# A change to a kernel

A Trainium2 kernel in Tile. Each change is traced through the code before it is run; then its result is given, and at the end why.

## The inputs

From the reference program:

~~~python
D_MODEL = 1024
BATCH = 1
SEQ = 512
DEPTH = 1
HEAD_DIM = 64
SB_HEADS = 8
DIL_PAIRS = ((128, 1), (512, 4), (2048, 16))
DIL_HEADS_PER_GROUP = 4
DIL_HEADS = DIL_HEADS_PER_GROUP * len(DIL_PAIRS)
SB_WIDTH = SB_HEADS * HEAD_DIM
DIL_WIDTH = DIL_HEADS * HEAD_DIM
DIL_OUT_WIDTH = DIL_HEADS_PER_GROUP * HEAD_DIM
IN_WIDTH = 3 * SB_WIDTH + 3 * DIL_WIDTH + 2 * D_MODEL
D_FF = ((8 * D_MODEL + 3 * 256 - 1) // (3 * 256)) * 256
Q_BLOCK = 128
RMS_EPS = 1e-6
ALIBI_MAX_BIAS = 8.0
SPLITS = tuple(int(c) for c in np.cumsum([SB_WIDTH, SB_WIDTH, SB_WIDTH, DIL_WIDTH, DIL_WIDTH, DIL_WIDTH, D_MODEL]))
kernel_name = "hybrid_stickbreak_dilated_gated"
_drawn_inputs = setup_inputs
def setup_inputs(seed: int = 0) -> dict:
    key = jax.random.key(seed)
    ks = jax.random.split(key, 11)
    f32 = jnp.float32
    def nrm(k, shape, fan_in):
        return jax.random.normal(k, shape, f32) * (fan_in ** -0.5)
    return {
        "x": jax.random.normal(ks[0], (BATCH, SEQ, D_MODEL), f32),
        "norm_mix_g": 1.0 + 0.01 * jax.random.normal(ks[1], (DEPTH, D_MODEL), f32),
        "w_in": nrm(ks[2], (DEPTH, D_MODEL, IN_WIDTH), D_MODEL),
        "w_sb_up": nrm(ks[3], (DEPTH, SB_WIDTH, D_MODEL), SB_WIDTH),
        "w_dil_up": nrm(ks[4], (DEPTH, DIL_OUT_WIDTH, D_MODEL), DIL_OUT_WIDTH),
        "w_out": nrm(ks[5], (DEPTH, D_MODEL, D_MODEL), D_MODEL),
        "norm_ffn_g": 1.0 + 0.01 * jax.random.normal(ks[6], (DEPTH, D_MODEL), f32),
        "w_ffn_in": nrm(ks[7], (DEPTH, D_MODEL, 2 * D_FF), D_MODEL),
        "w_ffn_out": nrm(ks[8], (DEPTH, D_FF, D_MODEL), D_FF),
        "norm_final_g": 1.0 + 0.01 * jax.random.normal(ks[9], (D_MODEL,), f32),
    }
def setup_inputs(seed=0):
    import zlib
    import numpy as np
    out = dict(_drawn_inputs(seed))
    spreads = {}
    factors = {'norm_mix_g': 8.0, 'norm_ffn_g': 7.821, 'norm_final_g': 5.701}
    for name, (base, spread) in spreads.items():
        noise = np.random.default_rng([zlib.crc32(name.encode()), seed]).standard_normal(out[name].shape)
        drawn = base * np.exp(spread * noise) if base else spread * noise
        out[name] = __import__('jax').numpy.asarray(drawn.astype(out[name].dtype))
    for name, factor in factors.items():
        out[name] = (out[name] * factor).astype(out[name].dtype)
    return out
~~~

## The kernel

This version passes the check below.

~~~python
import math
from contextlib import ExitStack, nullcontext
import concourse.bass as bass
import concourse.bass_isa as bass_isa
import concourse.tile as tile
from concourse import mybir
from concourse._compat import with_exitstack
from concourse.masks import make_identity
F32 = mybir.dt.float32
F32R = mybir.dt.float32r
BF16 = mybir.dt.bfloat16
AF = mybir.ActivationFunctionType
ALU = mybir.AluOpType
P = 128
S = 512
D = 1024
KD = D // P
DFF = 2816
KF = DFF // P
EPS = 1e-6
NEG = -(2.0 ** 100)
NOSYNC = mybir.DependencyInfo(mybir.DependencyClass.NoSync, mybir.DependencyReason.SCHED_ONLY)
BANKS = {"proj": 2, "att": 5, "o": 1}
RAW, NT, NR, NQ, NS = 3, 13, 8, 16, 8
@with_exitstack
def trunk_kernel(ctx, tc, xT, gains, w_in, w_up, w_o, w_f, w_d, bias, out):
    nc = tc.nc
    V, A, G, T = nc.vector, nc.scalar, nc.gpsimd, nc.tensor
    cp = ctx.enter_context(tc.tile_pool(name="cp", bufs=1))
    wp = ctx.enter_context(tc.tile_pool(name="wp", bufs=3))
    xp = ctx.enter_context(tc.tile_pool(name="xp", bufs=1))
    pp = ctx.enter_context(tc.tile_pool(name="pp", bufs=2, space=bass.MemoryType.PSUM))
    def bank(tag, name):
        return pp.tile([P, S], F32, tag=tag, name=name, bufs=BANKS[tag])
    warm = cp.tile([P, P], BF16)
    V.memset(warm, 0.0)
    pw = bank("o", "warm")
    for _ in range(9):
        T.matmul(pw, warm, warm.unsqueeze(1).to_broadcast([P, 4, P]), start=True, stop=True)
    A.preload_act_table_set("natural_log_exp_and_others")
    chunks = []
    def add_chunks(ap, n, per):
        for i in range(n):
            chunks.append((ap[i], per))
    add_chunks(w_in, 46, 1024)
    add_chunks(w_up, 8, 768)
    add_chunks(w_o, 8, 1024)
    add_chunks(w_f, 44, 1024)
    for f in range(KD):
        for o, n in ((0, 1024), (1024, 1024), (2048, 768)):
            chunks.append((w_d[f][:, o:o + n], n))
    raws, parts = {}, {}
    state = {"dma": 0, "split": 0}
    def dma_chunk(i):
        ap, n = chunks[i]
        r = wp.tile([P, 1024], F32, tag="raw", name=f"raw{i}", bufs=RAW)
        nc.sync.dma_start(out=r[:, :n], in_=ap)
        raws[i] = r
    def split_chunk(i):
        n = chunks[i][1]
        r = raws.pop(i)
        hi = wp.tile([P, 1024], F32R, tag="whi", name=f"whi{i}")
        lo = wp.tile([P, 1024], F32R, tag="wlo", name=f"wlo{i}")
        A.copy(hi[:, :n], r[:, :n])
        V.tensor_tensor(out=lo[:, :n], in0=r[:, :n], in1=hi[:, :n].bitcast(F32), op=ALU.subtract)
        parts[i] = (hi, lo)
    def weights(i, ahead=2):
        with tc.high_priority() if i > 4 else nullcontext():
            while state["split"] <= min(i + ahead, len(chunks) - 1):
                j = state["split"]
                while state["dma"] <= min(j + 2, len(chunks) - 1):
                    dma_chunk(state["dma"])
                    state["dma"] += 1
                split_chunk(j)
                state["split"] += 1
        return parts[i]
    def mm3(ps, shi, slo, mhi, mlo, first, last):
        T.matmul(ps, shi, mhi, start=first, stop=False)
        T.matmul(ps, shi, mlo, start=False, stop=False)
        T.matmul(ps, slo, mhi, start=False, stop=last)
    def split_to(hi, lo, src):
        A.copy(hi, src)
        V.tensor_tensor(out=lo, in0=src, in1=hi.bitcast(F32), op=ALU.subtract)
    xs, xh, xl = [], [], []
    sqp = ctx.enter_context(tc.tile_pool(name="sqp", bufs=2))
    gt = cp.tile([P, 24], F32)
    nc.gpsimd.dma_start(out=gt, in_=gains)
    def norm_split(k, x, gcol, hi, lo):
        g = gt[:, gcol + k:gcol + k + 1]
        i = A.mul(hi, x, g)
        V.scalar_tensor_tensor(out=lo, in0=x, scalar=g, in1=hi.bitcast(F32), op0=ALU.mult, op1=ALU.subtract)
        return i
    def norm_square(k, x, acc, name, after=None):
        sq = acc if k == 0 else sqp.tile([P, S], F32, tag="sq", name=f"sq{name}_{k}")
        i = A.activation(sq, x, AF.Square)
        if after is not None:
            tc.add_manual_dep(i.ins, after.ins.name, NOSYNC, reason="issue order")
        if k:
            G.tensor_tensor(out=acc, in0=acc, in1=sq, op=ALU.add)
    attp = tc.tile_pool(name="attp", bufs=1)
    ap_ = attp.__enter__()
    acc1 = cp.tile([P, S], F32, tag="acc", name="acc1")
    for i in range(2):
        raws[i] = wp.tile([P, 1024], F32, tag="raw", name=f"raw{i}", bufs=RAW)
        parts[i] = tuple(wp.tile([P, 1024], F32R, tag=f"w{t}", name=f"w{t}{i}") for t in ("hi", "lo"))
    state.update(dma=2, split=2)
    for k in range(KD):
        if k % 2 == 0:
            cs = slice(k * P, (k + 2) * P)
            for i in range(2):
                nc.sync.dma_start(out=raws[i][:, cs], in_=w_in[i][:, cs])
                if i == 0:
                    x = ap_.tile([P, S], F32, tag="t", name=f"x{k}", bufs=NT)
                    nc.sync.dma_start(out=x, in_=xT[k])
                    xs.append(x)
        else:
            x = ap_.tile([P, S], F32, tag="t", name=f"x{k}", bufs=NT)
            nc.sync.dma_start(out=x, in_=xT[k])
            xs.append(x)
    for k in range(KD):
        cs = slice(k * P, (k + 2) * P)
        if k % 2 == 0:
            split_to(parts[0][0][:, cs], parts[0][1][:, cs], raws[0][:, cs])
        hi = xp.tile([P, S], F32R, tag=f"xh{k}", name=f"xh{k}")
        lo = xp.tile([P, S], F32R, tag=f"xl{k}", name=f"xl{k}")
        last_split = norm_split(k, xs[k], 0, hi, lo)
        if k % 2 == 0:
            split_to(parts[1][0][:, cs], parts[1][1][:, cs], raws[1][:, cs])
        xh.append(hi)
        xl.append(lo)
    for k in range(KD):
        norm_square(k, xs[k], acc1, "1", last_split)
    ident = cp.tile([P, P], F32)
    make_identity(nc, ident)
    idb = cp.tile([P, P], BF16)
    V.tensor_copy(idb, ident)
    ones = cp.tile([P, P], F32)
    G.memset(ones, 1.0)
    mh = cp.tile([P, 8], F32)
    G.memset(mh, -0.5)
    tri0 = ap_.tile([P, S], F32, tag="t", name="tri0", bufs=NT)[:, :P]
    G.memset(tri0, -1.0)
    G.affine_select(out=tri0, in_=tri0, pattern=[[-1, P]], compare_op=ALU.is_ge, fill=0.0, base=0, channel_multiplier=1)
    tri = cp.tile([P, P], F32R)
    V.tensor_copy(tri, tri0)
    mask0 = ap_.tile([P, S], F32, tag="t", name="mask0", bufs=NT)[:, :2 * P].rearrange("p (a b) -> p a b", a=2)
    G.memset(mask0, NEG)
    G.affine_select(out=mask0, in_=mask0, pattern=[[0, 2], [-1, P]], compare_op=ALU.is_ge, fill=0.0, base=0, channel_multiplier=1)
    mask = cp.tile([P, 2, P], BF16)
    V.tensor_copy(mask, mask0)
    def blk(t, kind, c):
        if kind == 0:
            return t[:, c * P:(c + 1) * P]
        return t.rearrange("p (i c) -> p c i", c=4)[:, c, :]
    def row_factors(acc, sq, n, name):
        ps = bank("o" if name in "12" else "att", f"ss{name}")
        for t in (acc, sq):
            for j in range(n if t is not None else 0):
                T.matmul(ps[:, j:j + 1], blk(t, j // 4, j % 4), ones[:, 0:1], start=t is acc and j == 0,
                         stop=t is sq or sq is None, skip_group_check=True)
        ms = cp.tile([P, 8], F32, tag="ms", name=f"ms{name}")
        i = V.tensor_scalar(out=ms[:, :n], in0=ps[:, :n], scalar1=1.0 / D, scalar2=EPS, op0=ALU.mult, op1=ALU.add)
        r = cp.tile([P, 8], F32, tag="r", name=f"r{name}")
        G.tensor_tensor(out=r[:, :n], in0=ms[:, :n], in1=mh[:, :n], op=ALU.pow)
        return r, i
    def broadcast_rows(r, c0, n, name):
        dg = sqp.tile([P, S], F32, tag="sq", name=f"dg{name}")
        for c in range(n):
            d = dg[:, c * P:(c + 1) * P]
            if c % 2:
                A.mul(d, ident, r[:, c:c + 1])
            else:
                V.tensor_scalar_mul(d, ident, r[:, c:c + 1])
        ps = bank("o" if name in "12" else "att", f"rb{name}")
        T.matmul(ps[:, :n * P], ones, dg[:, :n * P], start=True, stop=True)
        return ps
    with tc.high_priority():
        r1, _ = row_factors(acc1, None, 8, "1")
        rbp = broadcast_rows(r1, 0, 4, "1")
        rb = cp.tile([P, S], F32, tag="rb", name="rb1")
        V.tensor_copy(rb, rbp)
    ci = [0]
    def next_weights(ahead=2):
        w = weights(ci[0], ahead)
        ci[0] += 1
        return w
    def product(ps, mh_, ml_, w, nk, first=True, last=True, k0=0):
        hi, lo = w
        for k in range(nk):
            cs = slice(k * P, (k + 1) * P)
            mm3(ps, hi[:, cs], lo[:, cs], mh_[k0 + k], ml_[k0 + k], first and k == 0, last and k == nk - 1)
    def proj_feature(name, scale=None, ps=None, blocks=False):
        if ps is None:
            ps = bank("proj", f"pj{name}")
            product(ps, xh, xl, next_weights(), KD)
        o = ap_.tile([P, S], F32, tag="qk", name=name, bufs=NQ)
        view = (lambda t, out=False: t.rearrange("p (c i) -> p i c" if out else "p (i c) -> p i c", c=4)) if blocks else (lambda t, out=False: t)
        with tc.high_priority():
            if scale is None:
                V.tensor_tensor(out=view(o, True), in0=view(ps), in1=view(rb), op=ALU.mult)
            else:
                V.scalar_tensor_tensor(out=view(o, True), in0=view(ps), scalar=scale, in1=view(rb), op0=ALU.mult, op1=ALU.mult)
        return o
    def proj_token(name, kind, wide):
        v = ap_.tile([P, 4, wide], F32, tag=name, name=name)
        nk = 1024 // wide
        if wide == 512:
            banks = [bank("att", f"pv{name}{c}") for c in range(4)]
            order = [(j, c) for j in range(KD // nk) for c in range(4)]
            w = {}
        else:
            w = {0: next_weights(), 1: next_weights(1)}
            order = [(j, c) for c in range(4) for j in range(KD // nk)]
            banks = {}
        for j, c in order:
            if j not in w:
                w[j] = next_weights()
            if c not in banks if wide != 512 else False:
                banks[c] = bank("proj", f"pv{name}{c}")
            ps = banks[c][:, :wide]
            whi, wlo = w[j]
            for i in range(nk):
                k = j * nk + i
                cs = slice(i * wide, (i + 1) * wide)
                mm3(ps, blk(xh[k], kind, c), blk(xl[k], kind, c), whi[:, cs], wlo[:, cs], k == 0, k == KD - 1)
            if j == KD // nk - 1:
                with tc.high_priority():
                    A.mul(v[:, c, :], ps, r1[:, 4 * kind + c:4 * kind + c + 1])
        return v
    def tt(name):
        return ap_.tile([P, S], F32, tag="t", name=name, bufs=NT)
    def rt(name):
        return ap_.tile([P, S], F32R, tag="rr", name=name, bufs=NR)
    def stack(name):
        return ap_.tile([P, S], F32R, tag="st", name=name, bufs=NS)
    o_hi, o_lo = [], []
    def split_out(name, src):
        if name[0] == "s":
            hi = ap_.tile([P, S], F32R, tag=f"oh{name}", name=f"oh{name}")
            lo = ap_.tile([P, S], F32R, tag=f"ol{name}", name=f"ol{name}")
        else:
            hi, lo = stack(f"oh{name}"), stack(f"ol{name}")
        split_to(hi, lo, src)
        o_hi.append(hi)
        o_lo.append(lo)
    def sb_pair(n, q, k, v, hb):
        hs = [slice(0, 64), slice(64, 128)]
        ks, qa, qb = [], [], []
        for h in range(2):
            ks.append(stack(f"ks{n}{h}"))
            qa.append(stack(f"qa{n}{h}"))
            qb.append(stack(f"qb{n}{h}"))
            A.copy(ks[h][hs[0]], k[hs[h]])
            V.tensor_tensor(out=ks[h][hs[1]], in0=k[hs[h]], in1=ks[h][hs[0]].bitcast(F32), op=ALU.subtract)
            for r in hs:
                A.copy(qa[h][r], q[hs[h]])
                V.tensor_tensor(out=qb[h][r], in0=q[hs[h]], in1=qa[h][r].bitcast(F32), op=ALU.subtract)
        def score(ps, o, h, a, start):
            ps = ps[:, o:o + S - a * P]
            if a < 3:
                T.matmul(ps, ks[h][:, a * P:(a + 1) * P], qa[h][:, a * P:], start=start, stop=False, skip_group_check=True)
                T.matmul(ps, ks[h][:, a * P:(a + 1) * P], qb[h][:, a * P:], start=False, stop=False, skip_group_check=True)
            else:
                T.matmul(ps, k[hs[h], a * P:], q[hs[h], a * P:], start=start, stop=False, skip_group_check=True)
        def scores(name, parts, masked):
            ps = bank("att", f"z{n}{name}")
            for i, (h, a, o) in enumerate(parts):
                score(ps, o, h, a, i == 0)
            T.matmul(ps.rearrange("p (a b) -> p a b", b=P)[:, masked, :], idb, mask[:, :len(parts)], start=False, stop=False, skip_group_check=True)
            return ps
        def breaks(name, ps):
            t = tt(f"t{n}{name}")
            A.activation(t, ps, AF.Abs)
            A.activation(t, t, AF.Exp, scale=-1.0)
            A.activation(t, t, AF.Ln, bias=1.0)
            V.scalar_tensor_tensor(out=t, in0=ps, scalar=0.0, in1=t, op0=ALU.max, op1=ALU.add)
            hi, lo = rt(f"h{n}{name}"), rt(f"l{n}{name}")
            split_to(hi, lo, t)
            T.matmul(ps, tri, hi, start=False, stop=False, skip_group_check=True)
            T.matmul(ps, tri, lo, start=False, stop=True, skip_group_check=True)
            return ps, t
        def total(name, t):
            r = tt(f"r{n}{name}")
            G.partition_all_reduce(r, t, P, bass_isa.ReduceOp.add)
            return r
        def later(ps, t, cs, r):
            V.tensor_tensor(out=t[:, cs], in0=ps[:, cs], in1=r, op=ALU.subtract)
            A.activation(t[:, cs], t[:, cs], AF.Exp)
        def plain(ps, t, cols):
            v = lambda y: y.rearrange("p (a b) -> p a b", b=P)[:, cols, :]
            A.activation(v(t), v(ps), AF.Exp)
        z13 = [scores(f"x{h}", [(h, 1, 0), (h, 3, 384)], slice(0, 4, 3)) for h in range(2)]
        z2 = scores("y", [(0, 2, 0), (1, 2, 256)], slice(0, 4, 2))
        b13 = [breaks(f"x{h}", z13[h]) for h in range(2)]
        b2 = breaks("y", z2)
        r13 = [total(f"x{h}", b13[h][1]) for h in range(2)]
        r2 = total("y", b2[1])
        plain(*b2, slice(0, 4, 2))
        for h in range(2):
            o = 256 * h
            later(*b2, slice(o + 128, o + 256), r13[h][:, 384:512])
            G.tensor_tensor(out=r2[:, o + 128:o + 256], in0=r2[:, o + 128:o + 256], in1=r13[h][:, 384:512], op=ALU.add)
            plain(*b13[h], slice(0, 4, 3))
            later(*b13[h], slice(128, 384), r2[:, o:o + 256])
            G.tensor_tensor(out=r13[h][:, 128:384], in0=r13[h][:, 128:384], in1=r2[:, o:o + 256], op=ALU.add)
        z0 = [scores(f"z{h}", [(h, 0, 0)], slice(0, 1)) for h in range(2)]
        b0 = [breaks(f"z{h}", z0[h]) for h in range(2)]
        for h in range(2):
            plain(*b0[h], slice(0, 1))
            later(*b0[h], slice(128, 512), r13[h][:, 0:384])
        po = bank("o", f"o{n}")
        for a in range(4):
            for h in range(2):
                if a == 0:
                    m = b0[h][1]
                elif a == 1:
                    m = b13[h][1][:, 0:384]
                elif a == 2:
                    m = b2[1][:, 256 * h:256 * h + 256]
                else:
                    m = b13[h][1][:, 384:512]
                c = (hb + h) * 64
                T.matmul(po[hs[h], a * P:], v[:, a, c:c + 64], m, start=a == 0, stop=a == 3, skip_group_check=True)
        split_out(f"s{n}", po)
    def by_token(t):
        return t.rearrange("p (c i) -> p i c", c=4)
    def by_block(t):
        return t.rearrange("p (i c) -> p i c", c=4)
    def dil_pair(n, q, k, v):
        hs = [slice(0, 64), slice(64, 128)]
        cb = [slice(c * P, (c + 1) * P) for c in range(4)]
        tl = [[], []]
        for g in range(4):
            ps = [bank("att", f"d{n}{h}{g}") for h in range(2)]
            gq = g % 3
            for c in range(1 if g == 3 else 0, 4):
                for h in range(2):
                    T.matmul(ps[h][:, cb[c]], k[gq][hs[h], cb[c - 1 if g == 3 else c]], q[gq][hs[h], cb[c]], start=True, stop=True)
            for h in range(2):
                t = tt(f"p{n}{h}{g}")
                c0 = 1 if g == 3 else 0
                vt = lambda y: y[:, c0 * P:].rearrange("p (c i) -> p c i", i=P)
                V.tensor_tensor(out=vt(t), in0=vt(ps[h]), in1=bt[:, 2 * n + h, g, :].unsqueeze(1).to_broadcast([P, 4 - c0, P]), op=ALU.add)
                tl[h].append(t)
        sums = []
        for h in range(2):
            t0, t1, t2, t3 = tl[h]
            m = tt(f"m{n}{h}")
            mb = tt(f"mb{n}{h}")
            V.tensor_tensor(out=mb, in0=t1, in1=t2, op=ALU.max)
            V.tensor_tensor(out=by_block(m), in0=by_block(t0), in1=by_token(mb), op=ALU.max)
            V.tensor_tensor(out=m[:, P:], in0=m[:, P:], in1=t3[:, P:], op=ALU.max)
            G.partition_all_reduce(mb, m, P, bass_isa.ReduceOp.max)
            for g, t in enumerate(tl[h]):
                if g in (1, 2):
                    V.tensor_tensor(out=by_token(t), in0=by_token(t), in1=by_block(mb), op=ALU.subtract)
                    A.activation(t, t, AF.Exp)
                else:
                    s = slice(P if g == 3 else 0, S)
                    V.tensor_tensor(out=t[:, s], in0=t[:, s], in1=mb[:, s], op=ALU.subtract)
                    A.activation(t[:, s], t[:, s], AF.Exp)
            G.tensor_tensor(out=m, in0=t1, in1=t2, op=ALU.add)
            G.tensor_tensor(out=by_block(mb), in0=by_block(t0), in1=by_token(m), op=ALU.add)
            G.tensor_tensor(out=mb[:, P:], in0=mb[:, P:], in1=t3[:, P:], op=ALU.add)
            sums.append(mb)
        pn = [bank("o", f"n{n}"), bank("att", f"nb{n}")]
        for g in (1, 2, 0, 3):
            o = pn[g in (1, 2)]
            for c in range(1 if g == 3 else 0, 4):
                for h in range(2):
                    cl = (2 * n + h) * 64
                    T.matmul(o[hs[h], cb[c]], v[g % 3][:, c - 1 if g == 3 else c, cl:cl + 64], tl[h][g][:, cb[c]],
                             start=g < 2 and c == 0, stop=g > 1 and c == 3, skip_group_check=True)
        pl = bank("att", f"dl{n}")
        for h in range(2):
            T.matmul(pl[hs[h]], ones[:, :64], sums[h], start=True, stop=True)
        rl = tt(f"rl{n}")
        nb = tt(f"ns{n}")
        A.copy(nb, pn[1])
        V.reciprocal(rl, pl)
        nt = tt(f"nt{n}")
        V.tensor_tensor(out=by_block(nt), in0=by_block(pn[0]), in1=by_token(nb), op=ALU.add)
        V.tensor_tensor(out=rl, in0=nt, in1=rl, op=ALU.mult)
        split_out(f"d{n}", rl)
    vs = None
    for n in range(4):
        first = [None, None]
        if n == 0:
            first = [bank("proj", f"first{i}") for i in range(2)]
            w = [next_weights(1 - i) for i in range(2)]
            for j in range(KD):
                for i in range(2):
                    cs = slice(j * P, (j + 1) * P)
                    mm3(first[i], w[i][0][:, cs], w[i][1][:, cs], xh[j], xl[j], j == 0, j == KD - 1)
        q = proj_feature(f"sq{n}", 0.125, first[0])
        k = proj_feature(f"sk{n}", None, first[1])
        if n == 0:
            vs = proj_token("vs", 0, 512)
        sb_pair(n, q, k, vs, 2 * n)
    bt = ap_.tile([P, 4, 512], F32, tag="vs", name="bt").rearrange("p a (b c) -> p a b c", b=4)
    nc.gpsimd.dma_start(out=bt.rearrange("p a b c -> p (a b c)"), in_=bias)
    qd, kd, vd = [], [], []
    for g in range(3):
        qd.append([proj_feature(f"dq{g}{i}", 0.125, blocks=g > 0) for i in range(2)])
        kd.append([proj_feature(f"dk{g}{i}", blocks=g > 0) for i in range(2)])
        if g == 0:
            vd.append(proj_token("vd0", 0, 256))
    v12 = proj_token("vd12", 1, 512)
    vd += [v12[:, :, 0:256], v12[:, :, 256:512]]
    for n in range(2):
        dil_pair(n, [t[n] for t in qd], [t[n] for t in kd], vd)
    gs, gd = [], []
    for f in range(KD):
        gs.append(proj_feature(f"gs{f}"))
        gd.append(proj_feature(f"gd{f}"))
    mhi, mlo = [], []
    for f in range(KD):
        whi, wlo = next_weights()
        p1 = bank("att", f"us{f}")
        product(p1, o_hi, o_lo, (whi, wlo), 4)
        p2 = bank("att", f"ud{f}")
        product(p2, o_hi, o_lo, (whi[:, 512:], wlo[:, 512:]), 2, k0=4)
        A.activation(gs[f], gs[f], AF.Sigmoid)
        A.activation(gd[f], gd[f], AF.Sigmoid)
        V.tensor_tensor(out=gs[f], in0=p1, in1=gs[f], op=ALU.mult)
        V.tensor_tensor(out=gd[f], in0=p2, in1=gd[f], op=ALU.mult)
        V.tensor_tensor(out=gs[f], in0=gs[f], in1=gd[f], op=ALU.add)
        hi = xp.tile([P, S], F32R, tag=f"xh{f}", name=f"mh{f}")
        lo = xp.tile([P, S], F32R, tag=f"xl{f}", name=f"ml{f}")
        split_to(hi, lo, gs[f])
        mhi.append(hi)
        mlo.append(lo)
    attp.__exit__(None, None, None)
    fp = ctx.enter_context(tc.tile_pool(name="fp", bufs=1))
    x2, uh, ul = [], [], []
    acc2 = cp.tile([P, S], F32, tag="acc", name="acc2")
    xall = fp.tile([P, KD, S], F32)
    for f in range(KD):
        x = xall[:, f, :]
        nc.gpsimd.dma_start(out=x, in_=xT[f])
        ps = bank("proj", f"po{f}")
        product(ps, mhi, mlo, next_weights(), KD)
        V.tensor_tensor(out=x, in0=ps, in1=x, op=ALU.add)
        hi = fp.tile([P, S], F32R, tag=f"uh{f}", name=f"uh{f}")
        lo = fp.tile([P, S], F32R, tag=f"ul{f}", name=f"ul{f}")
        norm_split(f, x, 8, hi, lo)
        norm_square(f, x, acc2, "2")
        x2.append(x)
        uh.append(hi)
        ul.append(lo)
    with tc.high_priority():
        r2, _ = row_factors(acc2, None, 4, "2")
        rbp2 = broadcast_rows(r2, 0, 4, "2")
        rb2 = cp.tile([P, S], F32, tag="rb", name="rb2")
        V.tensor_copy(rb2, rbp2)
    hh, hl = [], []
    for i in range(KF):
        pg = bank("att", f"pg{i}")
        product(pg, uh, ul, next_weights(), KD)
        pu = bank("att", f"pu{i}")
        product(pu, uh, ul, next_weights(), KD)
        a = fp.tile([P, S], F32, tag="fa", name=f"fa{i}", bufs=2)
        b = fp.tile([P, S], F32, tag="fb", name=f"fb{i}", bufs=2)
        V.tensor_tensor(out=a, in0=pg, in1=rb2, op=ALU.mult)
        A.activation(a, a, AF.Silu)
        V.tensor_tensor(out=b, in0=pu, in1=rb2, op=ALU.mult)
        V.tensor_tensor(out=a, in0=a, in1=b, op=ALU.mult)
        if i < KD:
            hi = xp.tile([P, S], F32R, tag=f"xh{i}", name=f"hh{i}")
            lo = xp.tile([P, S], F32R, tag=f"xl{i}", name=f"hl{i}")
        else:
            hi = fp.tile([P, S], F32R, tag=f"hh{i}", name=f"hh{i}")
            lo = fp.tile([P, S], F32R, tag=f"hl{i}", name=f"hl{i}")
        split_to(hi, lo, a)
        hh.append(hi)
        hl.append(lo)
    acc3 = cp.tile([P, S], F32, tag="acc", name="acc3")
    def finish_block(f, ps, cs):
        x = x2[f][:, cs]
        added = V.tensor_tensor(out=x, in0=ps[:, cs], in1=x, op=ALU.add)
        if f < KD - 1:
            sq = acc3 if f == 0 else sqp.tile([P, S], F32, tag="sq", name=f"sq3_{f}")
            A.activation(sq, x, AF.Square)
            if f:
                G.tensor_tensor(out=acc3, in0=acc3, in1=sq, op=ALU.add)
        else:
            A.activation(lsq[:, cs], x, AF.Square)
        A.mul(x, x, gt[:, 16 + f:17 + f])
        return added
    for f in range(KD - 1):
        ps = bank("proj", f"pd{f}")
        for j, nk in ((0, 8), (8, 8), (16, 6)):
            product(ps, hh, hl, next_weights(), nk, j == 0, j == 16, k0=j)
        finish_block(f, ps, slice(0, S))
    ws = [next_weights(2 - j) for j in range(3)]
    lsq = sqp.tile([P, S], F32, tag="sq", name="lsq")
    hs = S // 2
    def scale_rows(cs, rb3, rs3, parts, after=()):
        for i, (eng, f, n) in enumerate(parts):
            y = xall[:, f:f + n, cs]
            if eng is G:
                for j in range(n):
                    G.tensor_tensor(out=y[:, j], in0=y[:, j], in1=rs3, op=ALU.mult)
                continue
            op = V.tensor_tensor(out=y, in0=y, in1=rb3[:, :hs].unsqueeze(1).to_broadcast([P, n, hs]), op=ALU.mult)
            if after:
                tc.add_manual_dep(op.ins, after[min(i // 2, len(after) - 1)].ins.name, NOSYNC, reason="issue order")
        for _, f, n in parts:
            nc.sync.dma_start(out=out[f:f + n, :, cs].rearrange("f p t -> p f t"), in_=xall[:, f:f + n, cs])
    pending = None
    for half in range(2):
        cs = slice(half * hs, (half + 1) * hs)
        ps = bank("proj", f"pd7{half}")
        for w, j, nk in zip(ws, (0, 8, 16), (8, 8, 6)):
            product(ps[:, cs], [t[:, cs] for t in hh], [t[:, cs] for t in hl], w, nk, j == 0, j == 16, k0=j)
        added = finish_block(KD - 1, ps, cs)
        if half:
            pw = bank("proj", "warm2")
            for _ in range(4):
                T.matmul(pw, warm, warm.unsqueeze(1).to_broadcast([P, 4, P]), start=True, stop=True)
        r3, ms3 = row_factors(acc3[:, cs], lsq[:, cs], 2, f"3{half}")
        rb3 = broadcast_rows(r3, 0, 2, f"3{half}")
        rs3 = sqp.tile([P, S], F32, tag="sq", name=f"rs3{half}")[:, :hs]
        A.copy(rs3, rb3[:, :hs])
        if half:
            scale_rows(*pending, [(V, 0, 2), (V, 2, 2), (V, 4, 2), (G, 6, 2)], after=(added, ms3))
            scale_rows(cs, rb3, rs3, [(V, 0, 1), (V, 1, 2), (V, 3, 2), (G, 6, 2), (V, 5, 1)])
        pending = (cs, rb3, rs3)
def _layout(inputs, np):
    def feature(w, cols):
        k = w.shape[0] // P
        return w[:, cols].reshape(k, P, P).transpose(1, 0, 2).reshape(P, k * P)
    def token(w, wide):
        n = D * wide // (P * 1024)
        return list(w.reshape(n, D // (P * n), P, wide).transpose(0, 2, 1, 3).reshape(n, P, 1024))
    def fb(c0, i):
        return slice(c0 + i * P, c0 + (i + 1) * P)
    w = inputs["w_in"][0]
    ch = []
    for n in range(4):
        ch.append(feature(w, fb(0, n)))
        ch.append(feature(w, fb(512, n)))
        if n == 0:
            ch += token(w[:, 1024:1536], 512)
    for g in range(3):
        ch += [feature(w, fb(1536, 2 * g + i)) for i in range(2)]
        ch += [feature(w, fb(2304, 2 * g + i)) for i in range(2)]
        if g == 0:
            ch += token(w[:, 3072:3328], 256)
    ch += token(w[:, 3328:3840], 512)
    for f in range(KD):
        ch.append(feature(w, fb(3840, f)))
        ch.append(feature(w, fb(4864, f)))
    wf, wd = inputs["w_ffn_in"][0], inputs["w_ffn_out"][0]
    fch = []
    for i in range(KF):
        fch.append(feature(wf, fb(0, i)))
        fch.append(feature(wf, fb(DFF, i)))
    up = [np.concatenate([feature(inputs["w_sb_up"][0], fb(0, f)), feature(inputs["w_dil_up"][0], fb(0, f))], axis=1) for f in range(KD)]
    gains = [inputs[n].reshape(KD, P).transpose(1, 0) for n in ("norm_mix_g", "norm_ffn_g", "norm_final_g")]
    return {
        "in_xT_dram": inputs["x"][0].transpose(1, 0).reshape(KD, P, S),
        "in_gains_dram": np.concatenate(gains, axis=1),
        "in_w_in_dram": np.stack(ch),
        "in_w_up_dram": np.stack(up),
        "in_w_out_dram": np.stack([feature(inputs["w_out"][0], fb(0, f)) for f in range(KD)]),
        "in_w_ffn_in_dram": np.stack(fch),
        "in_w_ffn_out_dram": np.stack([feature(wd, fb(0, f)) for f in range(KD)]),
    }
def _alibi(np):
    slopes = np.exp2(-8.0 * np.arange(1, 13, dtype=np.float32) / np.float32(12)).astype(np.float32)
    kk, qq = np.arange(P)[:, None], np.arange(P)[None, :]
    t = np.zeros((P, 4, 4, P), np.float32)
    for h in range(4):
        same = (kk % 4) == (qq % 4)
        cases = [
            (slopes[h], qq - kk, qq >= kk, 1),
            (slopes[4 + h], qq - kk, qq >= kk, 4),
            (slopes[8 + h], qq // 4 - kk // 4, same & (qq >= kk), 16),
            (slopes[h], P + qq - kk, kk >= qq, 1),
        ]
        for g, (sl, dist, ok, dil) in enumerate(cases):
            t[:, h, g, :] = np.where(ok, -(sl * (dist * dil).astype(np.float32)), np.float32(-1e30))
    return t.reshape(P, 16 * P)
def kernel(**inputs):
    import numpy as np
    import concourse.bacc as bacc
    from concourse.bass_utils import run_bass_kernel_spmd
    inputs = {n: np.asarray(a) for n, a in inputs.items()}
    arrays = {n: np.ascontiguousarray(a) for n, a in _layout(inputs, np).items()}
    arrays["in_bias_dram"] = _alibi(np)
    nc = bacc.Bacc("TRN2", target_bir_lowering=False, num_devices=1)
    args = [nc.dram_tensor(n, a.shape, mybir.dt.from_np(a.dtype), kind="ExternalInput").ap() for n, a in arrays.items()]
    args.append(nc.dram_tensor("out_0_dram", (KD, P, S), F32, kind="ExternalOutput").ap())
    with tile.TileContext(nc, schedule_with_timeline_sim=True) as tc:
        trunk_kernel(tc, *args)
    r = run_bass_kernel_spmd(nc, [arrays], core_ids=[0])
    got = r.results[0]["out_0_dram"]
    return np.ascontiguousarray(got.reshape(D, S).transpose(1, 0)).reshape(1, S, D)
~~~

## The check

Each version is built for the chip and then run in the instruction-level simulator with its race detector on. The run must end, and the outputs must be finite and agree with the reference within bounds. A version can fail by a data race, a semaphore race, a deadlock, NaN or inf, wrong values, a read of memory that it has not written, or a refusal by the build. The simulator fills memory that was never written with NaN and refuses most reads of bytes that still belong to an earlier tile. Tile gives a tile its slot at its first write; tiles of one tag take their slots in the order in which the code first writes them, while other ready work may be reordered; a deadlock over slots is found when the kernel is built.

## Change 1, to the kernel above

~~~diff
--- before.py
+++ after.py
@@ -21,7 +21,7 @@
 NEG = -(2.0 ** 100)
 NOSYNC = mybir.DependencyInfo(mybir.DependencyClass.NoSync, mybir.DependencyReason.SCHED_ONLY)
 BANKS = {"proj": 2, "att": 5, "o": 1}
-RAW, NT, NR, NQ, NS = 3, 13, 8, 16, 8
+RAW, NT, NR, NQ, NS = 3, 14, 10, 16, 4
 @with_exitstack
 def trunk_kernel(ctx, tc, xT, gains, w_in, w_up, w_o, w_f, w_d, bias, out):
     nc = tc.nc
@@ -143,6 +143,8 @@
     G.affine_select(out=tri0, in_=tri0, pattern=[[-1, P]], compare_op=ALU.is_ge, fill=0.0, base=0, channel_multiplier=1)
     tri = cp.tile([P, P], F32R)
     V.tensor_copy(tri, tri0)
+    less = cp.tile([P, P], F32R)
+    V.tensor_scalar_mul(less, ones, -1.0)
     mask0 = ap_.tile([P, S], F32, tag="t", name="mask0", bufs=NT)[:, :2 * P].rearrange("p (a b) -> p a b", a=2)
     G.memset(mask0, NEG)
     G.affine_select(out=mask0, in_=mask0, pattern=[[0, 2], [-1, P]], compare_op=ALU.is_ge, fill=0.0, base=0, channel_multiplier=1)
@@ -245,29 +247,16 @@
         o_lo.append(lo)
     def sb_pair(n, q, k, v, hb):
         hs = [slice(0, 64), slice(64, 128)]
-        ks, qa, qb = [], [], []
-        for h in range(2):
-            ks.append(stack(f"ks{n}{h}"))
-            qa.append(stack(f"qa{n}{h}"))
-            qb.append(stack(f"qb{n}{h}"))
-            A.copy(ks[h][hs[0]], k[hs[h]])
-            V.tensor_tensor(out=ks[h][hs[1]], in0=k[hs[h]], in1=ks[h][hs[0]].bitcast(F32), op=ALU.subtract)
-            for r in hs:
-                A.copy(qa[h][r], q[hs[h]])
-                V.tensor_tensor(out=qb[h][r], in0=q[hs[h]], in1=qa[h][r].bitcast(F32), op=ALU.subtract)
-        def score(ps, o, h, a, start):
-            ps = ps[:, o:o + S - a * P]
-            if a < 3:
-                T.matmul(ps, ks[h][:, a * P:(a + 1) * P], qa[h][:, a * P:], start=start, stop=False, skip_group_check=True)
-                T.matmul(ps, ks[h][:, a * P:(a + 1) * P], qb[h][:, a * P:], start=False, stop=False, skip_group_check=True)
-            else:
-                T.matmul(ps, k[hs[h], a * P:], q[hs[h], a * P:], start=start, stop=False, skip_group_check=True)
-        def scores(name, parts, masked):
-            ps = bank("att", f"z{n}{name}")
-            for i, (h, a, o) in enumerate(parts):
-                score(ps, o, h, a, i == 0)
-            T.matmul(ps.rearrange("p (a b) -> p a b", b=P)[:, masked, :], idb, mask[:, :len(parts)], start=False, stop=False, skip_group_check=True)
-            return ps
+        zx = [bank("att", f"zx{n}{h}") for h in range(2)]
+        zy = bank("att", f"zy{n}")
+        def place(h, a):
+            if a == 2:
+                return zy[:, 256 * h:256 * h + 256]
+            return zx[h][:, 0:384] if a == 1 else zx[h][:, 384:512]
+        def score(ps, h, a, start):
+            T.matmul(ps, k[hs[h], a * P:(a + 1) * P], q[hs[h], a * P:], start=start, stop=False, skip_group_check=True)
+        def masked(ps, blocks, m):
+            T.matmul(ps.rearrange("p (a b) -> p a b", b=P)[:, blocks, :], idb, mask[:, :m], start=False, stop=False, skip_group_check=True)
         def breaks(name, ps):
             t = tt(f"t{n}{name}")
             A.activation(t, ps, AF.Abs)
@@ -276,51 +265,55 @@
             V.scalar_tensor_tensor(out=t, in0=ps, scalar=0.0, in1=t, op0=ALU.max, op1=ALU.add)
             hi, lo = rt(f"h{n}{name}"), rt(f"l{n}{name}")
             split_to(hi, lo, t)
-            T.matmul(ps, tri, hi, start=False, stop=False, skip_group_check=True)
-            T.matmul(ps, tri, lo, start=False, stop=True, skip_group_check=True)
-            return ps, t
-        def total(name, t):
-            r = tt(f"r{n}{name}")
-            G.partition_all_reduce(r, t, P, bass_isa.ReduceOp.add)
-            return r
-        def later(ps, t, cs, r):
-            V.tensor_tensor(out=t[:, cs], in0=ps[:, cs], in1=r, op=ALU.subtract)
-            A.activation(t[:, cs], t[:, cs], AF.Exp)
-        def plain(ps, t, cols):
-            v = lambda y: y.rearrange("p (a b) -> p a b", b=P)[:, cols, :]
-            A.activation(v(t), v(ps), AF.Exp)
-        z13 = [scores(f"x{h}", [(h, 1, 0), (h, 3, 384)], slice(0, 4, 3)) for h in range(2)]
-        z2 = scores("y", [(0, 2, 0), (1, 2, 256)], slice(0, 4, 2))
-        b13 = [breaks(f"x{h}", z13[h]) for h in range(2)]
-        b2 = breaks("y", z2)
-        r13 = [total(f"x{h}", b13[h][1]) for h in range(2)]
-        r2 = total("y", b2[1])
-        plain(*b2, slice(0, 4, 2))
+            return t, (hi, lo)
+        def take(ps, w, parts, cs, last=False):
+            for i, t in enumerate(parts):
+                T.matmul(ps, w, t[:, cs], start=False, stop=last and i == 1, skip_group_check=True)
+        for h, a, start in ((0, 2, True), (1, 1, True), (0, 1, True), (1, 3, False), (0, 3, False)):
+            score(place(h, a), h, a, start)
+        for h in range(2):
+            masked(zx[h], slice(0, 4, 3), 2)
+        zz = [bank("att", f"zz{n}{h}") for h in range(2)]
+        score(zy[:, 256:], 1, 2, False)
+        for h in range(2):
+            score(zz[h], h, 0, True)
+        masked(zy, slice(0, 4, 2), 2)
+        for h in range(2):
+            masked(zz[h], slice(0, 1), 1)
+        bx = [breaks(f"x{h}", zx[h]) for h in range(2)]
+        by = breaks("y", zy)
+        bz = [breaks(f"z{h}", zz[h]) for h in range(2)]
+        full = slice(0, S)
+        for h in range(2):
+            take(zx[h], tri, bx[h][1], full)
+        take(zy, tri, by[1], full)
         for h in range(2):
             o = 256 * h
-            later(*b2, slice(o + 128, o + 256), r13[h][:, 384:512])
-            G.tensor_tensor(out=r2[:, o + 128:o + 256], in0=r2[:, o + 128:o + 256], in1=r13[h][:, 384:512], op=ALU.add)
-            plain(*b13[h], slice(0, 4, 3))
-            later(*b13[h], slice(128, 384), r2[:, o:o + 256])
-            G.tensor_tensor(out=r13[h][:, 128:384], in0=r13[h][:, 128:384], in1=r2[:, o:o + 256], op=ALU.add)
-        z0 = [scores(f"z{h}", [(h, 0, 0)], slice(0, 1)) for h in range(2)]
-        b0 = [breaks(f"z{h}", z0[h]) for h in range(2)]
-        for h in range(2):
-            plain(*b0[h], slice(0, 1))
-            later(*b0[h], slice(128, 512), r13[h][:, 0:384])
+            take(zy[:, o + 128:o + 256], less, bx[h][1], slice(384, 512), h == 1)
+            take(zx[h][:, 256:384], less, bx[h][1], slice(384, 512))
+            take(zx[h][:, 128:384], less, by[1], slice(o, o + 256), True)
+        A.activation(by[0], zy, AF.Exp)
+        for h in range(2):
+            A.activation(bx[h][0], zx[h], AF.Exp)
+        for h in range(2):
+            take(zz[h], tri, bz[h][1], full)
+            take(zz[h][:, 128:512], less, bx[h][1], slice(0, 384))
+            take(zz[h][:, 256:512], less, by[1], slice(256 * h, 256 * h + 256))
+            take(zz[h][:, 384:512], less, bx[h][1], slice(384, 512), True)
+            A.activation(bz[h][0], zz[h], AF.Exp)
         po = bank("o", f"o{n}")
-        for a in range(4):
+        for a in (3, 2, 1, 0):
             for h in range(2):
                 if a == 0:
-                    m = b0[h][1]
+                    m = bz[h][0]
                 elif a == 1:
-                    m = b13[h][1][:, 0:384]
+                    m = bx[h][0][:, 0:384]
                 elif a == 2:
-                    m = b2[1][:, 256 * h:256 * h + 256]
+                    m = by[0][:, 256 * h:256 * h + 256]
                 else:
-                    m = b13[h][1][:, 384:512]
+                    m = bx[h][0][:, 384:512]
                 c = (hb + h) * 64
-                T.matmul(po[hs[h], a * P:], v[:, a, c:c + 64], m, start=a == 0, stop=a == 3, skip_group_check=True)
+                T.matmul(po[hs[h], a * P:], v[:, a, c:c + 64], m, start=a == 3, stop=a == 0, skip_group_check=True)
         split_out(f"s{n}", po)
     def by_token(t):
         return t.rearrange("p (c i) -> p i c", c=4)
~~~

### Trace

1. The hunks, in order.
 - Constants: `NT` 13→14, `NR` 8→10, `NS` 8→4 (tags "t", "rr", "st").
 - New `less`, [128,128] F32R in `cp`, written by VectorE from `ones`.
 - `sb_pair` head: the `ks/qa/qb` stacks go. Five "att" banks appear (`zy`, two `zx`, two `zz`), and scores become plain fp32 matmuls with K=64.
 - `sb_pair` body: the GpSimd all-reduces and VectorE subtractions become `take(... less ...)` matmuls into PSUM. One whole-bank Exp follows per bank, and `po` accumulates over a = 3,2,1,0.

2. Does SBUF still fit? In the attention phase, in bytes:
 - `attp`: t 28672, qk 32768, rr 20480, st 8192, oh/ol of the s pairs 16384, vs 8192, vd0 4096, vd12 8192. Sum 126976.
 - `xp` 32768, `wp` 36864, `sqp` 4096. Sum 73728.
 - `cp`: 256+96+2048+512+256+512+32+512+512+512+32+32+2048 = 7360.
 - Total 208064, against about 212800 usable. The earlier total was 209600, so this phase shrinks by 1536 bytes.
 - The FFN phase only gains the 512 bytes of `less`; `fp` is about 112 KiB and has room. Space closes.

3. Is 4 enough for "st"? Its only users now are `hi, lo = stack(f"oh{name}"), stack(f"ol{name}")` for d0 and d1, which is four tiles held until the up-products. No fifth request exists, so no cycle.

4. "rr": `breaks` runs five times per pair with hi and lo each, so ten tiles, all live until the `zz` takes. `NR` is 10. The next pair's hx0 waits for a take of the previous pair, which depends on nothing in the next pair. "t": five per pair; the dilated part already fitted in 13. Closed.

5. PSUM "att": first writes go in the order zy, zx1, zx0, zz0, zz1, five of five banks. No `breaks` or `take` needs a sixth, and `po` uses tag "o". Before pair 0, four `pv` banks are freed by `A.mul`, which waits on nothing in `sb_pair`. No slot deadlock.

6. `less`: `V.tensor_scalar_mul(less, ones, -1.0)` comes after `G.memset(ones, 1.0)`, so the bytes are written first. The output dtype is F32R and -1 is exact. The moving operands `hi, lo` are F32R, written by `split_to`. Stationary [128,128] and moving up to 512 columns are legal.

7. Written bits.
 - zy: (0,2) with start clears the bank and writes 0:256. (1,2) without start finds 256:512 clear and overwrites.
 - zx[h]: a=1 starts 0:384, then a=3 overwrites 384:512.
 - zz[h]: a=0 starts all 512.
 - Masks come after both score parts: `slice(0, 4, 3)` gives blocks 0 and 3, the diagonals of a=1 and a=3; `slice(0, 4, 2)` gives 0 and 2 for zy; zz has block 0 with `mask[:, :1]`.
 - The Trainium skill (PSUM) says that the hardware allows a synchronised read in the middle of an accumulation group, which covers `breaks` reading before the takes on the chip. Different engines on one bank are ordered by Tile. Closed.

8. Values. Output row j of `tri` is minus the sum over p≥j; `less` gives minus the whole block sum, replacing the subtraction of `total`.
 - a=2, queries 384..511: zy o+128:o+256 takes bx 384:512 (a=3). Right.
 - a=1: columns 128:384 are queries 256..511 and take by o:o+256 (a=2); columns 256:384 take a=3. Right.
 - a=0: 128:512 takes a=1, 256:512 takes a=2, 384:512 takes a=3. Right.
 - Masked places hold about -2^100, their softplus is 0 and their Exp is 0. Corrections are at most ordinary magnitudes, so Exp stays finite.
 - The hi plus lo split keeps the sums close to fp32, and scores are now plain fp32 products.

9. `t` is overwritten by `A.activation(bx[h][0], zx[h], AF.Exp)` after `split_to` has read it; the takes read hi and lo, not t. Tile orders that write after the read. Every `take` into zx[h] stands before its Exp, likewise zy and zz. Closed.

10. `po`: a=3 with start clears the bank for the two quadrants of each h and writes 384:512. a=2 writes 256:512: the first 128 columns overwrite, the rest accumulate. a=1 and a=0 widen likewise, so all 512 columns are written before `split_out`. The two h start in different quadrants, so neither clears the other. Their K is 128, so the row tile is the same.

11. Row tiles are the sharper question. `k[hs[h], ...]` starts at partition 0 or 64, so h=0 and h=1 use different row tiles. The Trainium skill (PSUM) says different row tiles must not write one bank at the same time. zx[h] and zz[h] have one h each, but zy takes (0,2) on rows 0-63 and (1,2) on rows 64-127. Formerly a=2 scores used K=128 stacks, so this is new.
 In code order, six other instructions stand between: (1,1), (0,1), (1,3), (0,3), then the two K=128 masks on zx. (0,1) needs the row group that (0,2) uses, and the masks need all rows. The TensorE page states that matmuls start and finish in program order. So by the time (1,2) issues, (0,2) has been followed by full-row work on the array.

12. Can the scheduler pull (1,2) up next to (0,2)? That needs zy to have a slot while zx1 has none.
 - Pairs 1 to 3: the two projections of the pair, 24 matmuls each, precede the scores in priority, and the previous Exps that free the banks run meanwhile. Normally all banks are free when scores start, and priority keeps code order.
 - Pair 0: four banks are held by `pv` and the fifth is free for zy. If TensorE idles during `proj_token` with q and k ready, (0,2) then (1,2) could issue back to back. Weights arrive about 0.5 MiB per 24 matmuls with chunks ahead, so TensorE should stay busy. At j=3 the banks free one by one under `tc.high_priority()`, so zx1 and zx0 get slots near the end. The hazard is possible, not forced.
 The masked(zy) matmul is K=128 and overlaps both row groups, so it adds no hazard.

13. K=64 fp32 operands start at 0 or 64 for both k and q, matching each other. `scalar_tensor_tensor` in `breaks` has one PSUM input. Engine legality holds.

14. Weighing: space, slots, written bits, sums and masks all close. The riskiest access is `score(zy[:, 256:], 1, 2, False)`, closed by the masks `masked(zx[h], slice(0, 4, 3), 2)` between it and (0,2), provided the schedule keeps that order. The forecast is a pass; the residual risk is a PSUM bank conflict in zy.

Verdict before the run: it passes the check (chance of passing: 77 in 100).

### Result

The version failed with a data race.

~~~text
PsumBankConflict: PSUM bank conflict (core 0): PE WRITE(zy0_435) and the earlier PE WRITE(zy0_435) both use PSUM bank 4, partitions 0-31, and nothing orders them: the earlier instruction is PE instruction #172 and engine PE is only synchronized with PE instructions through #159. PSUM collision: two Tensor Engine matmuls from different row tiles (stationary operands at SBUF partitions 0 and 64, tiling mode 64x128) write the same PSUM bank quadrant (partitions 0-127 and 0-127) without ordering. The PE array runs different row tiles of one tiling mode concurrently; on trn2 this is NRT error 1004 (PSUM_COLLISION) at 4 or more fp32 columns per matmul and silently wrong sums at 1-2 columns.
Prior Instruction I-436 :  PE Matmult wait:S[DVE_49]>=32 out=[dt.float32@zy0_435_set:[[512, 128], [1, 256]]] in=[dt.float32@sq0_284_set+256:[[512, 64], [1, 256]], dt.float32@sk0_286_set+256:[[512, 64], [1, 128]]] start_tensor_calc=True stop_tensor_calc=False tile_size=(64, 128) tile_position=(0, 0) 
Current Instruction I-445 :  PE Matmult out=[dt.float32@zy0_435_set+256:[[512, 128], [1, 256]]] in=[dt.float32@sq0_284_set+33024:[[512, 64], [1, 256]], dt.float32@sk0_286_set+33024:[[512, 64], [1, 128]]] start_tensor_calc=False stop_tensor_calc=False tile_size=(64, 128) tile_position=(64, 0) 
~~~

## Trying a fix

Step 11 found this fault: `zy0_435` takes I-436 from row tile 0 and I-445 from row tile 64, unordered, since PE is synchronized only through #159, before #172. The masks do not order them. A repair must give both `a == 2` scores one row tile.

~~~diff
--- before.py
+++ after.py
@@ -146,4 +146,6 @@
     less = cp.tile([P, P], F32R)
     V.tensor_scalar_mul(less, ones, -1.0)
+    kz = ap_.tile([P, 2, P], F32, tag="kz", name="kz")
+    G.memset(kz, 0.0)
     mask0 = ap_.tile([P, S], F32, tag="t", name="mask0", bufs=NT)[:, :2 * P].rearrange("p (a b) -> p a b", a=2)
     G.memset(mask0, NEG)
@@ -248,4 +250,6 @@
     def sb_pair(n, q, k, v, hb):
         hs = [slice(0, 64), slice(64, 128)]
+        for h in range(2):
+            V.tensor_copy(kz[hs[h], h, :], k[hs[h], 2 * P:3 * P])
         zx = [bank("att", f"zx{n}{h}") for h in range(2)]
         zy = bank("att", f"zy{n}")
@@ -255,5 +259,8 @@
             return zx[h][:, 0:384] if a == 1 else zx[h][:, 384:512]
         def score(ps, h, a, start):
-            T.matmul(ps, k[hs[h], a * P:(a + 1) * P], q[hs[h], a * P:], start=start, stop=False, skip_group_check=True)
+            if a == 2:
+                T.matmul(ps, kz[:, h, :], q[:, a * P:], start=start, stop=False, skip_group_check=True)
+            else:
+                T.matmul(ps, k[hs[h], a * P:(a + 1) * P], q[hs[h], a * P:], start=start, stop=False, skip_group_check=True)
         def masked(ps, blocks, m):
             T.matmul(ps.rearrange("p (a b) -> p a b", b=P)[:, blocks, :], idb, mask[:, :m], start=False, stop=False, skip_group_check=True)
~~~

Every write of `zy` now has K=128, and the zero half of `kz` cancels the other head's queries. Each `zx` and `zz` bank keeps one head. `kz` adds 1024 bytes, so 209088 of about 212800. The next pair's copies wait only for earlier scores, so no cycle forms. The remaining risk is a later fault in the reversed `po` sums or the new takes that the first stop hid, which is judged small. Chance of passing: 86 in 100.

The patched version passed the check.

The run confirms that both heads' scores may share `zy` once `kz` gives them K=128; it was not run on a chip. This cures the fault, at the price of a memset, copies, and one `kz` that chains the pairs. "A repair must give both" is false: separate banks or a real wait would also do. "Wait only for earlier scores" is false: the copies also wait for `k` and, in pair 0, the memset.

## Why change 1 failed

The deciding rule is on the Trainium skill's PSUM page: different row tiles of one tiling mode must not write one bank × quadrant at once, and software must order them. Disjoint columns do not help. Before the change, K=128 stacks under a = 2 and one head per bank at a = 3 kept them apart. A chip would be harmed if the writes overlapped; whether they would is unclear.

The trace in hindsight. Step 11 had the exact pair and the rule, then set them aside because of the matmuls placed between. That is not a wait, nor proof that the scheduler keeps them there. Step 12 allowed that in pair 0 "(0,2) then (1,2) could issue back to back", but discounted it with "TensorE should stay busy", an unsupported timing guess. Step 14 then passed it "provided the schedule keeps that order".

The printed code showed enough: one `zy`, two K=64 operands at starts 0 and 64, and no other engine's access between the two writes that would force a wait. That should have ranked as the leading fault.

Whether the scheduler moved the second score up, or the checker gave the intervening masks no credit, is not shown. The space, slots, written bits and sums that the trace closed raised no failure in the patched version.

To carry over. When K=128 matmuls are replaced by K=64 ones at different start partitions, list every row tile that writes each PSUM bank. Two of one tiling mode that write one bank × quadrant need a cure such as a real synchronisation between them, separate banks, or operands brought to one row tile (here padded with zeros); disjoint columns and matmuls placed between in the code do not settle it.
